# A change to a kernel

A Trainium2 kernel in Tile for eight cores. Each change is traced through the code before it is run; then its result is given, and at the end why.

## The inputs

From the reference program:

~~~python
D_MODEL = 2048
BATCH = 1
SEQ = 512
DEPTH = 1
P_DIM = 256
CHUNK = 64
MIX_WIDTH = D_MODEL
MLSTM_WIDTH = MIX_WIDTH // 2
MLSTM_HEADS = 8
MLSTM_HEAD_DIM = MLSTM_WIDTH // MLSTM_HEADS
QK_CONV = 4
POOL_WIDTH = MIX_WIDTH - MLSTM_WIDTH
POOL_WINDOWS = (2, 4, 8, 16)
POOL_GROUPS = len(POOL_WINDOWS)
POOL_GROUP_WIDTH = POOL_WIDTH // POOL_GROUPS
D_FF = 4 * D_MODEL
IN_COLS = 4 * MLSTM_WIDTH + 2 * MLSTM_HEADS + POOL_WIDTH
SPLITS = [MLSTM_WIDTH, 2 * MLSTM_WIDTH, 3 * MLSTM_WIDTH, 4 * MLSTM_WIDTH,
          4 * MLSTM_WIDTH + MLSTM_HEADS, 4 * MLSTM_WIDTH + 2 * MLSTM_HEADS]
EPS = 1e-6
kernel_name = "hybrid_mlstm_pool_stream_block"
_drawn_inputs = setup_float32
def setup_float32(seed: int = 0) -> dict:
    key = jax.random.key(0)
    ks = jax.random.split(key, 24)
    H = MLSTM_HEADS
    nrm = lambda k, shape, s: jax.random.normal(k, shape, jnp.float32) * s
    gain = lambda k, shape: 1.0 + 0.05 * jax.random.normal(k, shape, jnp.float32)
    f_bias = jnp.linspace(3.0, 6.0, H, dtype=jnp.float32)
    b_gates = jnp.concatenate([
        nrm(ks[3], (DEPTH, H), 0.1),
        f_bias[None, :] + nrm(ks[4], (DEPTH, H), 0.1)], axis=-1)
    return {
        "x": nrm(ks[0], (BATCH, SEQ, D_MODEL), 1.0),
        "p": nrm(ks[1], (DEPTH, BATCH, SEQ, P_DIM), 1.0),
        "w_in": nrm(ks[2], (DEPTH, D_MODEL, IN_COLS), D_MODEL ** -0.5),
        "b_gates": b_gates,
        "w_qk_conv": nrm(ks[5], (DEPTH, QK_CONV, 2 * MLSTM_WIDTH), QK_CONV ** -0.5),
        "g_mlstm": gain(ks[6], (DEPTH, MLSTM_WIDTH)),
        "w_pool": nrm(ks[7], (DEPTH, POOL_GROUPS, POOL_GROUP_WIDTH, POOL_GROUP_WIDTH), POOL_GROUP_WIDTH ** -0.5),
        "pool_scale": gain(ks[8], (DEPTH, POOL_WIDTH)),
        "w_out": nrm(ks[9], (DEPTH, MIX_WIDTH, D_MODEL), MIX_WIDTH ** -0.5),
        "g_mix_pre": gain(ks[10], (DEPTH, D_MODEL)),
        "g_mix_post": gain(ks[11], (DEPTH, D_MODEL)),
        "w_ff1": nrm(ks[12], (DEPTH, D_MODEL, D_FF), D_MODEL ** -0.5),
        "w_ff2": nrm(ks[13], (DEPTH, D_FF, D_MODEL), D_FF ** -0.5),
        "g_ff_pre": gain(ks[14], (DEPTH, D_MODEL)),
        "g_ff_post": gain(ks[15], (DEPTH, D_MODEL)),
        "w_ple_proj": nrm(ks[16], (DEPTH, P_DIM, D_MODEL), P_DIM ** -0.5),
        "w_ple_gate": nrm(ks[17], (DEPTH, D_MODEL, D_MODEL), D_MODEL ** -0.5),
        "g_ple_gate": gain(ks[18], (DEPTH, D_MODEL)),
        "g_ple_post": gain(ks[19], (DEPTH, D_MODEL)),
    }
def setup_float32(seed=0):
    import zlib
    import numpy as np
    out = dict(_drawn_inputs(seed))
    spreads = {}
    factors = {'g_mlstm': 3.085, 'g_ple_gate': 5.804}
    for name, (base, spread) in spreads.items():
        noise = np.random.default_rng([zlib.crc32(name.encode()), seed]).standard_normal(out[name].shape)
        drawn = base * np.exp(spread * noise) if base else spread * noise
        out[name] = __import__('jax').numpy.asarray(drawn.astype(out[name].dtype))
    for name, factor in factors.items():
        out[name] = (out[name] * factor).astype(out[name].dtype)
    return out
def setup_inputs():
    return {k: jnp.asarray(v).astype(jnp.bfloat16) for k, v in setup_float32(0).items()}
~~~

## The kernel

This version passes the check below.

~~~python
import numpy as np
import ml_dtypes
import concourse.bass as bass
import concourse.tile as tile
from concourse import mybir
BF = mybir.dt.bfloat16
F32 = mybir.dt.float32
ACT = mybir.ActivationFunctionType
ALU = mybir.AluOpType
ALL8 = ("core_a", "core_b", "hbm")
EPS = 1e-6
D = 2048
GRP = [list(range(8))]
WINDOWS = (2, 4, 8, 16)
def input_shard_spec():
    return {
        "w_ff1": (None, None, ALL8),
        "w_ff2": (None, ALL8, None),
    }
def const_f32():
    i = np.arange(128)
    ident = np.eye(128, dtype=np.float32)
    tri = np.concatenate([(i[:, None] <= i[None, :]).astype(np.float32), np.ones((128, 128), np.float32)], 1)
    grp = ((i[:, None] % 32) == (i[None, :] % 32)).astype(np.float32) / D
    return np.concatenate([ident, tri, grp], 1)
def const_bf():
    i = np.arange(128)
    ident = np.eye(128, dtype=np.float32)
    mask = np.where(i[:, None] <= i[None, :], 0.0, -1e30).astype(np.float32)
    j = np.arange(32)
    sel = [((j[None, :] // 16 == t) & (j[None, :] % 16 == i[:, None] % 16)).astype(np.float32) for t in range(2)]
    return np.concatenate([ident, mask] + sel, 1).astype(ml_dtypes.bfloat16)
def pool_table():
    i = np.arange(128)
    tabs = []
    for c in range(8):
        w = WINDOWS[c // 2]
        d = i[None, :] - i[:, None]
        band = ((d >= 0) & (d < w)).astype(np.float64)
        eye = np.eye(128)
        first = band / np.minimum(i + 1, w)[None, :] - eye
        diag = band / w - eye
        off = ((d + 128 >= 0) & (d + 128 < w)).astype(np.float64) / w
        tabs.append(np.concatenate([first, diag, off], 1))
    return np.concatenate(tabs, 0).astype(ml_dtypes.bfloat16)
def kernel(tc, ins, outs):
    nc = tc.nc
    out = outs[0]
    pid = nc.partition_id()
    PE, V, S, G, SP = nc.tensor, nc.vector, nc.scalar, nc.gpsimd, nc.sync
    cf_d = nc.inline_tensor(const_f32(), name="cf_tab")
    cb_d = nc.inline_tensor(const_bf(), name="cb_tab")
    pt_d = nc.inline_tensor(pool_table(), name="pool_tab")
    x2 = ins["x"][0]
    p2 = ins["p"][0, 0]
    w_in = ins["w_in"][0].rearrange("(kt p) c -> p kt c", p=128)
    w_out = ins["w_out"][0]
    w_ff1 = ins["w_ff1"][0].rearrange("(kt p) c -> p kt c", p=128)
    w_ff2 = ins["w_ff2"][0].rearrange("(kt p) c -> p kt c", p=128)
    w_gate = ins["w_ple_gate"][0].rearrange("(kt p) c -> p kt c", p=128)
    w_pp = ins["w_ple_proj"][0].rearrange("(kt p) c -> p kt c", p=128)
    S.preload_act_table_set("natural_log_exp_and_others")
    with (
        tc.sbuf_pool(name="fix", bufs=1) as fix,
        tc.sbuf_pool(name="reg", bufs=1) as reg,
        tc.sbuf_pool(name="wrk", bufs=2) as wrk,
        tc.sbuf_pool(name="snd", bufs=3) as sndp,
        tc.psum_pool(name="mm", bufs=4) as mmp,
        tc.psum_pool(name="tp", bufs=2) as tpp,
        tc.psum_pool(name="sm", bufs=2) as smp,
    ):
        def mm(name):
            return mmp.tile([128, 512], F32, name=name, tag="mm")
        def sm(shape, name):
            return smp.tile(shape, F32, name=name, tag="sm")
        KB = 1024
        xt = [reg.tile([128, D], BF, name=f"x{i}", offset=4 * KB * i) for i in range(4)]
        xnT = [reg.tile([128, 16, 256], BF, name=f"xnT{h}", offset=16 * KB + 8 * KB * h) for h in range(2)]
        wqk = reg.tile([128, 16, 256], BF, name="wqk", offset=32 * KB)
        wnat = reg.tile([128, 16, 400], BF, name="wnat", offset=40 * KB)
        junk = reg.tile([128, D], BF, name="junk", offset=40 * KB + 12800)
        FT0 = 40 * KB + 12800 + 4096
        wpp = reg.tile([128, 2, D], BF, name="wpp", offset=FT0)
        WO0 = FT0 + 8 * KB
        wop = reg.tile([128, 2, D], BF, name="wop", offset=WO0)
        F10 = WO0 + 8 * KB
        wf1 = reg.tile([128, 16, 1024], BF, name="wf1", offset=F10)
        cf = fix.tile([128, 512], F32, name="cf")
        cb = fix.tile([128, 320], BF, name="cb")
        rows = fix.tile([64, 128], BF, name="rows")
        bg = fix.tile([128, 16], BF, name="bg")
        gml = fix.tile([128, 128], BF, name="gml")
        ptab = fix.tile([128, 3, 128], BF, name="ptab")
        wpl = fix.tile([128, 256], BF, name="wpl")
        woh = fix.tile([128, D], BF, name="woh")
        xo = [fix.tile([128, 512], BF, name=f"xo{h}") for h in range(2)]
        po = [fix.tile([32, 256], BF, name=f"po{h}") for h in range(2)]
        gbc = {g: fix.tile([128, 512], BF, name="bc_" + g) for g in ("g_mix_post", "g_ff_post", "g_ple_post")}
        V.memset(rows[:], 0.0)
        for lt in range(2):
            SP.dma_start(out=xt[lt][:], in_=x2[128 * lt:128 * lt + 128, :])
        S.dma_start(out=cb[:], in_=cb_d[:, :])
        S.dma_start(out=rows[0:16, :], in_=ins["g_mix_pre"][0].rearrange("(r c) -> r c", c=128))
        S.dma_start(out=rows[16:32, :], in_=ins["g_ff_pre"][0].rearrange("(r c) -> r c", c=128))
        S.dma_start(out=rows[32:48, :], in_=ins["g_ple_gate"][0].rearrange("(r c) -> r c", c=128))
        for j in range(2):
            SP.dma_start(out=wqk[:, :, 128 * j:128 * j + 128], in_=w_in[:, :, bass.ds(pid * 128 + 1024 * j, 128)])
        G.dma_start(out=rows[48:52, :], in_=ins["w_qk_conv"][0][:, bass.ds(pid * 128, 128)])
        G.dma_start(out=rows[52:56, :], in_=ins["w_qk_conv"][0][:, bass.ds(pid * 128 + 1024, 128)])
        G.dma_start(
            out=rows[56:58, :],
            in_=ins["pool_scale"][0].rearrange("(r c) -> r c", c=128)[bass.ds((pid // 2) * 2, 2), :],
        )
        G.dma_start(out=cf[:], in_=cf_d[:, :])
        G.dma_start(out=bg[:], in_=ins["b_gates"][0:1, :].to_broadcast([128, 16]))
        G.dma_start(out=gml[:], in_=ins["g_mlstm"][0:1, bass.ds(pid * 128, 128)].to_broadcast([128, 128]))
        G.dma_start(out=ptab[:], in_=pt_d[bass.ds(pid * 128, 128), :].rearrange("p (a b) -> p a b", a=3))
        G.dma_start(out=wpl[:], in_=ins["w_pool"][0].rearrange("g c d -> (g c) d")[bass.ds(pid * 128, 128), :])
        for lt in range(2, 4):
            SP.dma_start(out=xt[lt][:], in_=x2[128 * lt:128 * lt + 128, :])
        SP.dma_start(out=wnat[:, :, 0:128], in_=w_in[:, :, bass.ds(pid * 128 + 2048, 128)])
        SP.dma_start(out=wnat[:, :, 128:144], in_=w_in[:, :, 4096:4112])
        SP.dma_start(out=wnat[:, :, 144:272], in_=w_in[:, :, bass.ds(pid * 128 + 4112, 128)])
        SP.dma_start(out=wnat[:, :, 272:400], in_=w_in[:, :, bass.ds(pid * 128 + 3072, 128)])
        SP.dma_start(out=wop[:], in_=w_out[bass.ds((pid // 2) * 256 + 1024, 256), :].rearrange("(k p) c -> p k c", p=128))
        SP.dma_start(out=woh[:], in_=w_out[bass.ds(pid * 128, 128), :])
        for h in range(2):
            for n in range(4):
                SP.dma_start(out=xo[h][32 * n:32 * n + 32, :], in_=x2[bass.ds(pid * 32 + 256 * h, 32), 512 * n:512 * n + 512])
            SP.dma_start(out=po[h][:], in_=p2[bass.ds(pid * 32 + 256 * h, 32), :])
        for gname in gbc:
            for n in range(4):
                SP.dma_start(out=gbc[gname][32 * n:32 * n + 32, :], in_=ins[gname][0:1, 512 * n:512 * n + 512].to_broadcast([32, 512]))
        SP.dma_start(out=wpp[:], in_=w_pp)
        for q in range(4):
            SP.dma_start(out=wf1[:, 4 * q:4 * q + 4, :], in_=w_ff1[:, 4 * q:4 * q + 4, :])
        identb, maskb = cb[:, 0:128], cb[:, 128:256]
        sel = [cb[:, 256:288], cb[:, 288:320]]
        identf, trif, grpf = cf[:, 0:128], cf[:, 128:384], cf[:, 384:512]
        onesq = fix.tile([128, 128], F32, name="onesq")
        V.memset(onesq[:], 1.0)
        epst = fix.tile([128, 1], F32, name="epst")
        V.memset(epst[:], EPS)
        gT = fix.tile([128, 64], F32, name="gT")
        gps = tpp.tile([128, 64], BF, name="gps", tag="tp")
        PE.transpose(gps[:], rows[:], cb[0:64, 0:64])
        V.tensor_copy(gT[:], gps[:])
        def rsqrt_col(dst, src, scale):
            S.activation(dst, src, ACT.Ln, bias=epst[:], scale=scale)
            S.activation(dst, dst, ACT.Exp, scale=-0.5)
        xrs = fix.tile([128, 4, 2], F32, name="xrs")
        RB = [wrk.tile([128, 256], F32, name=f"RB{h}", tag="rl") for h in range(2)]
        def x_tr(lt):
            h, l2 = lt // 2, lt % 2
            for b in range(2):
                tp = tpp.tile([128, 8, 128], BF, name="xtp", tag="tp")
                for k in range(8):
                    PE.transpose(tp[:, k, :], xt[lt][:, (8 * b + k) * 128:(8 * b + k) * 128 + 128], identb)
                V.tensor_tensor(
                    xnT[h][:, 8 * b:8 * b + 8, l2 * 128:l2 * 128 + 128], tp[:],
                    gT[:, 8 * b:8 * b + 8].unsqueeze(2).to_broadcast([128, 8, 128]), ALU.mult)
        def x_stat(lt):
            S.activation(junk[:], xt[lt][:], ACT.Square, accum_out=xrs[:, lt, 0:1])
            rsqrt_col(xrs[:, lt, 0:1], xrs[:, lt, 0:1], 1.0 / D)
            V.tensor_scalar(xrs[:, lt, 1:2], xrs[:, lt, 0:1], -1.0, None, ALU.mult)
        def x_bcast(h):
            ps = sm([128, 256], "rbp")
            for l2 in range(2):
                dg = wrk.tile([128, 128], F32, name="dg", bufs=1)
                V.tensor_scalar(dg[:], identf, xrs[:, 2 * h + l2, 0:1], None, ALU.mult)
                PE.matmul(ps[:, 128 * l2:128 * l2 + 128], lhsT=onesq[:], rhs=dg[:], start=True, stop=True)
            S.activation(RB[h][:], ps[:], ACT.Copy)
        qkr = fix.tile([128, 2, 3 + 512], F32, name="qkr")
        V.memset(qkr[:, :, 0:3], 0.0)
        qkT = fix.tile([128, 2, 512], BF, name="qkT")
        v1 = fix.tile([128, 4, 129], BF, name="v1")
        V.memset(v1[:, :, 128:129], 1.0)
        un = fix.tile([128, 4, 128], BF, name="un")
        acol = fix.tile([128, 4], F32, name="acol")
        carry = fix.tile([1, 2], F32, name="carry")
        Wp = fix.tile([128, D], BF, name="Wp")
        r1 = [fix.tile([128, 4, 2, 512], BF, name=f"rcv{h}") for h in range(2)]
        hna = [fix.tile([128, 8, 512], BF, name=f"hna{h}") for h in range(2)]
        def sigmoid_inplace(t):
            V.tensor_scalar(t, t, 1e18, 1.0, ALU.min, ALU.add)
            S.activation(t, t, ACT.Ln)
            S.activation(t, t, ACT.Exp, scale=-1.0)
        go = [wrk.tile([128, 2, 128], F32, name=f"go{h}", bufs=1) for h in range(2)]
        gcol = [wrk.tile([128, 2, 2], F32, name=f"gcol{h}", bufs=1) for h in range(2)]
        def qk_proj(h):
            c0 = 256 * h
            qk = mm("qk")
            for j in range(2):
                for kt in range(16):
                    PE.matmul(qk[:, 256 * j:256 * j + 256], lhsT=wqk[:, kt, 128 * j:128 * j + 128], rhs=xnT[h][:, kt, :],
                              start=(kt == 0), stop=(kt == 15))
            V.tensor_tensor(qkr[:, :, 3 + c0:3 + c0 + 256], qk[:].rearrange("p (j t) -> p j t", j=2),
                            RB[h][:].unsqueeze(1).to_broadcast([128, 2, 256]), ALU.mult)
            z = wrk.tile([128, 2, 256], F32, name="z", bufs=1)
            for j in range(2):
                w0 = 48 + 4 * j
                V.tensor_scalar(z[:, j, :], qkr[:, j, c0 + 3:c0 + 259], gT[:, w0 + 3:w0 + 4], None, ALU.mult)
                for k in range(3):
                    V.scalar_tensor_tensor(z[:, j, :], qkr[:, j, c0 + k:c0 + k + 256], gT[:, w0 + k:w0 + k + 1], z[:, j, :], ALU.mult, ALU.add)
            sg = wrk.tile([128, 2, 256], F32, name="sg", bufs=1)
            S.activation(sg[:], z[:], ACT.Exp, scale=-1.0)
            sigmoid_inplace(sg[:])
            V.tensor_tensor(qkT[:, :, c0:c0 + 256], z[:], sg[:], ALU.mult)
        def vg_proj(lt):
            h, l2 = lt // 2, lt % 2
            pn = mm("pn")
            for kt in range(16):
                PE.matmul(pn[:, 0:144], lhsT=xnT[h][:, kt, 128 * l2:128 * l2 + 128], rhs=wnat[:, kt, 0:144],
                          start=(kt == 0), stop=(kt == 15))
            gt = wrk.tile([128, 16], F32, name="gt")
            V.scalar_tensor_tensor(gt[:], pn[:, 128:144], xrs[:, lt, 0:1], bg[:], ALU.mult, ALU.add)
            V.tensor_copy(gcol[h][:, l2, 0:1], gt[:, bass.ds(pid, 1)])
            V.tensor_copy(gcol[h][:, l2, 1:2], gt[:, bass.ds(pid + 8, 1)])
            S.activation(v1[:, lt, 0:128], pn[:, 0:128], ACT.Copy, scale=xrs[:, lt, 0:1])
        def uo_proj(lt):
            h, l2 = lt // 2, lt % 2
            pn = mm("pn")
            for kt in range(16):
                PE.matmul(pn[:, 0:256], lhsT=xnT[h][:, kt, 128 * l2:128 * l2 + 128], rhs=wnat[:, kt, 144:400],
                          start=(kt == 0), stop=(kt == 15))
            V.tensor_scalar(un[:, lt, :], pn[:, 0:128], xrs[:, lt, 0:1], None, ALU.mult)
            g = go[h][:, l2, :]
            S.activation(g, pn[:, 128:256], ACT.Exp, scale=xrs[:, lt, 1:2])
            sigmoid_inplace(g)
            V.tensor_tensor(g, g, gml[:], ALU.mult)
        hT = [fix.tile([128, 2, 8, 16], BF, name=f"hT{h}") for h in range(2)]
        pT = [fix.tile([128, 2, 8, 16], BF, name=f"pT{h}") for h in range(2)]
        def perm_dst(t, l2):
            return t[:, :, 4 * l2:4 * l2 + 4, :].rearrange("p t s i -> p s t i")
        Mbs, Pts, nms, expms, hhs = [None] * 2, [None] * 2, [None] * 4, [None] * 2, [None] * 4
        def gate_rows(h):
            ax = wrk.tile([128, 2], F32, name="ax")
            lf = wrk.tile([128, 2], F32, name="lf")
            S.activation(ax[:], gcol[h][:, :, 1], ACT.Abs)
            S.activation(ax[:], ax[:], ACT.Exp, scale=-1.0)
            S.activation(ax[:], ax[:], ACT.Ln, bias=1.0)
            V.scalar_tensor_tensor(lf[:], gcol[h][:, :, 1], 0.0, ax[:], ALU.min, ALU.subtract)
            rp = sm([1, 512], "rp")
            PE.matmul(rp[:, 0:256], lhsT=lf[:, 0:1], rhs=trif[:, 0:256], start=True, stop=False)
            PE.matmul(rp[:, 128:256], lhsT=lf[:, 1:2], rhs=trif[:, 0:128], start=False, stop=True)
            for l2 in range(2):
                PE.matmul(rp[:, 256 + 128 * l2:384 + 128 * l2], lhsT=gcol[h][:, l2, 0:1], rhs=identf, start=True, stop=True)
            brow = wrk.tile([1, 256], F32, name="brow", bufs=1)
            Mrow = wrk.tile([1, 256], F32, name="Mrow", bufs=1)
            V.tensor_scalar(brow[:], rp[:, 0:256], 0.0 if h == 0 else carry[:, 0:1], None, ALU.add)
            ar = wrk.tile([1, 256], F32, name="ar", bufs=1)
            V.tensor_tensor(ar[:], rp[:, 256:512], brow[:], ALU.subtract)
            V.tensor_tensor_scan(Mrow[:], ar[:], ar[:], 0.0 if h == 0 else carry[:, 1:2], ALU.max, ALU.max)
            nM = wrk.tile([1, 256], F32, name="nM", bufs=1)
            V.tensor_scalar(nM[:], Mrow[:], -1.0, None, ALU.mult)
            bm = wrk.tile([1, 256], F32, name="bm", bufs=1)
            V.tensor_tensor(bm[:], brow[:], Mrow[:], ALU.add)
            if h == 0:
                V.tensor_copy(carry[:, 0:1], brow[:, 255:256])
                V.tensor_copy(carry[:, 1:2], Mrow[:, 255:256])
            return ar, nM, bm
        def gate_cols(h, ar, nM, bm):
            cp = sm([128, 4], "cp")
            for l2 in range(2):
                PE.matmul(cp[:, l2:l2 + 1], lhsT=ar[:, 128 * l2:128 * l2 + 128], rhs=onesq[0:1, 0:1], start=True, stop=True)
                PE.matmul(cp[:, 2 + l2:3 + l2], lhsT=bm[:, 128 * l2:128 * l2 + 128], rhs=onesq[0:1, 0:1], start=True, stop=True)
            V.tensor_copy(acol[:, 2 * h:2 * h + 2], cp[:, 0:2])
            expms[h] = wrk.tile([128, 2], F32, name="expm")
            S.activation(expms[h][:], cp[:, 2:4], ACT.Exp, scale=-1.0)
            Mb = mm("Mb")
            PE.matmul(Mb[:, 0:256], lhsT=onesq[0:1, :], rhs=nM[:], start=True, stop=True)
            PE.matmul(Mb[:, 256:512], lhsT=onesq[0:1, :], rhs=nM[:], start=True, stop=False)
            PE.matmul(Mb[:, 256:512].rearrange("p (a b) -> p a b", a=2), lhsT=identb,
                      rhs=maskb.unsqueeze(1).to_broadcast([128, 2, 128]), start=False, stop=True)
            Mbs[h] = Mb
        def scores(h):
            c0, Mb = 256 * h, Mbs[h]
            Pts[h] = []
            for jt in range(2 * h + 2):
                W = wrk.tile([128, 256], F32, name="W")
                sp = mm("sp")
                P = wrk.tile([128, 256], BF, name=f"P{jt}", bufs=1)
                lo = 0
                if jt < 2 * h:
                    S.activation(W[:], Mb[:, 0:256], ACT.Exp, bias=acol[:, jt:jt + 1])
                elif jt == 2 * h:
                    S.activation(W[:, 0:128], Mb[:, 256:384], ACT.Exp, bias=acol[:, jt:jt + 1])
                    S.activation(W[:, 128:256], Mb[:, 128:256], ACT.Exp, bias=acol[:, jt:jt + 1])
                else:
                    lo = 128
                    S.activation(W[:, 128:256], Mb[:, 384:512], ACT.Exp, bias=acol[:, jt:jt + 1])
                PE.matmul(sp[:, lo:256], lhsT=qkT[:, 1, 128 * jt:128 * jt + 128], rhs=qkT[:, 0, c0 + lo:c0 + 256], start=True, stop=True)
                V.scalar_tensor_tensor(P[:, lo:256], sp[:, lo:256], 128.0 ** -0.5, W[:, lo:256], ALU.mult, ALU.mult)
                Pts[h].append(P)
        def numer(lt):
            h, l2 = lt // 2, lt % 2
            nm = mm("nm")
            for jt in range(lt + 1):
                PE.matmul(nm[:, 0:129], lhsT=Pts[h][jt][:, 128 * l2:128 * l2 + 128], rhs=v1[:, jt, :], start=(jt == 0), stop=(jt == lt))
            dn = wrk.tile([128, 1], F32, name="dn")
            V.scalar_tensor_tensor(dn[:], nm[:, 128:129], -1.0, expms[h][:, l2:l2 + 1], ALU.mult, ALU.max)
            V.tensor_tensor(dn[:], nm[:, 128:129], dn[:], ALU.max)
            V.reciprocal(dn[:], dn[:])
            ss = wrk.tile([128, 1], F32, name="hss")
            jk = wrk.tile([128, 128], BF, name="jk")
            S.activation(jk[:], nm[:, 0:128], ACT.Square, scale=dn[:], accum_out=ss[:])
            rsqrt_col(ss[:], ss[:], 1.0 / 128)
            V.tensor_tensor(ss[:], ss[:], dn[:], ALU.mult)
            hh = wrk.tile([128, 128], BF, name="hh")
            V.scalar_tensor_tensor(hh[:], nm[:, 0:128], ss[:], go[h][:, l2, :], ALU.mult, ALU.mult)
            hhs[lt] = hh
        def h_tr(lt):
            h, l2 = lt // 2, lt % 2
            tp = tpp.tile([128, 128], BF, name="htp", tag="tp")
            PE.transpose(tp[:], hhs[lt][:], identb)
            V.tensor_copy(perm_dst(hT[h], l2), tp[:].rearrange("p (s t i) -> p s t i", s=4, t=2))
        def pooling(lt):
            h, l2 = lt // 2, lt % 2
            pp = mm("pp")
            PE.matmul(pp[:, 0:128], lhsT=un[:, lt, :], rhs=ptab[:, 0 if lt == 0 else 1, :], start=True, stop=(lt == 0))
            if lt > 0:
                PE.matmul(pp[:, 0:128], lhsT=un[:, lt - 1, :], rhs=ptab[:, 2, :], start=False, stop=True)
            S.activation(perm_dst(pT[h], l2), pp[:, 0:128].rearrange("p (s t i) -> p s t i", s=4, t=2), ACT.Copy)
        def make_wp():
            tp = tpp.tile([128, 2, 128], BF, name="wtp", tag="tp")
            wT = wrk.tile([128, 2, 128], BF, name="wT")
            for k in range(2):
                PE.transpose(tp[:, k, :], wpl[:, 128 * k:128 * k + 128], identb)
                V.tensor_scalar(wT[:, k, :], tp[:, k, :], gT[:, 56 + k:57 + k], None, ALU.mult)
            for n in range(4):
                ps = mm("wps")
                for k in range(2):
                    PE.matmul(ps[:], lhsT=wT[:, k, :], rhs=wop[:, k, 512 * n:512 * n + 512], start=(k == 0), stop=(k == 1))
                S.activation(Wp[:, 512 * n:512 * n + 512], ps[:], ACT.Copy)
        def exchange(h, produce, stream, between=None):
            between = between or {}
            with tc.collective(replica_groups=GRP, shared_outs=[r1[h][:]], sems=1, stream=stream) as cc:
                (sem,) = cc.sems
                total = 0
                for n in range(4):
                    snd = sndp.tile([128, 2, 512], BF, name="snd")
                    for t in range(2):
                        ps = mm("ps")
                        produce(n, t, ps)
                        if t == 0:
                            S.activation(snd[:, t, :], ps[:], ACT.Copy)
                        else:
                            V.tensor_copy(snd[:, t, :], ps[:])
                        if t == 1:
                            total += cc.remote_dma_broadcast_einops(
                                r1[h][:, n, :, :], snd[:], remote_sem=sem,
                                rearrange="R (S i) t f -> S (R i) t f", sizes={"i": 16})
                        if 2 * n + t in between:
                            between[2 * n + t]()
                cc.wait_inc(sem, total, acquire=[r1[h][:]])
        def gather(h, mine, stream):
            with tc.collective(replica_groups=GRP, shared_outs=[hna[h][:]], sems=1, stream=stream) as cc:
                (sem,) = cc.sems
                inc = cc.remote_dma_broadcast_einops(hna[h][:], mine, remote_sem=sem, repeat="R p f -> S p R f")
                cc.wait_inc(sem, inc, acquire=[hna[h][:]])
        def row_ms(src):
            jk = wrk.tile([128, 512], BF, name="rj", bufs=1)
            ss = wrk.tile([128, 1], F32, name="rss")
            S.activation(jk[:], src, ACT.Square, accum_out=ss[:])
            ps = sm([128, 1], "rps")
            PE.matmul(ps[:], lhsT=grpf, rhs=ss[:], start=True, stop=True)
            return ps
        hres = [fix.tile([128, 512], BF, name=f"hres{h}") for h in range(2)]
        hbf = [fix.tile([128, 512], BF, name=f"hbf{h}") for h in range(2)]
        st = [fix.tile([128, 8], F32, name=f"st{h}") for h in range(2)]
        def post_sum(h, gpost, mid=None):
            ps = mm("sum")
            for t in range(2):
                for n in range(4):
                    PE.matmul(ps[32 * n:32 * n + 32, :], lhsT=sel[t], rhs=r1[h][:, n, t, :], start=(t == 0), stop=(t == 1),
                              tile_position=(0, 32 * n))
            if mid:
                mid()
            ms = row_ms(ps[:])
            tmp = wrk.tile([128, 512], F32, name="tmp", tag="z", bufs=1)
            V.tensor_tensor(tmp[:], ps[:], gpost[:], ALU.mult)
            return tmp, ms
        def post_res(h, tmp, ms, resid, deferred):
            c = st[h]
            if deferred:
                S.activation(c[:, 3:4], ms[:], ACT.Ln, bias=epst[:], scale=c[:, 1:2])
                S.activation(c[:, 4:5], c[:, 3:4], ACT.Exp, scale=-0.5, bias=c[:, 2:3])
            else:
                rsqrt_col(c[:, 4:5], ms[:], 1.0)
            V.scalar_tensor_tensor(hbf[h][:], tmp[:], c[:, 4:5], resid, ALU.mult, ALU.add)
            V.scalar_tensor_tensor(hres[h][:], tmp[:], c[:, 4:5], resid, ALU.mult, ALU.add)
        def ff_stat(h):
            c, ms = st[h], row_ms(hres[h][:])
            S.activation(c[:, 0:1], ms[:], ACT.Ln, bias=epst[:], scale=1.0)
            S.activation(c[:, 1:2], c[:, 0:1], ACT.Exp, scale=-2.0)
            V.tensor_scalar(c[:, 2:3], c[:, 0:1], -1.0, None, ALU.mult)
        def gate_stat(h):
            c, ms = st[h], row_ms(hres[h][:])
            rsqrt_col(c[:, 5:6], ms[:], 1.0)
            V.tensor_scalar(c[:, 6:7], c[:, 5:6], -1.0, None, ALU.mult)
        def pre_tr(h, gcol0):
            tp = tpp.tile([128, 4, 4, 32], BF, name="hntp", tag="tp")
            for kk in range(4):
                PE.transpose(tp[:, kk, :, :].rearrange("p n t -> p (n t)"), hbf[h][:, 128 * kk:128 * kk + 128], identb)
            hn = wrk.tile([128, 4, 4, 32], BF, name="hn")
            V.tensor_tensor(hn[:], tp[:], gT[:, gcol0:gcol0 + 16].rearrange("p (n k) -> p k n", n=4).unsqueeze(3).to_broadcast([128, 4, 4, 32]), ALU.mult)
            return hn
        es = [fix.tile([128, 512], F32, name=f"es{h}") for h in range(2)]
        def make_e(h):
            tp = tpp.tile([128, 2, 32], BF, name="ptp", tag="tp")
            for k in range(2):
                PE.transpose(tp[:, k, :], po[h][:, 128 * k:128 * k + 128], cb[0:32, 0:32])
            pTt = wrk.tile([128, 2, 32], BF, name="pTt")
            V.tensor_copy(pTt[:], tp[:])
            ps = mm("eps")
            for k in range(2):
                for n in range(4):
                    PE.matmul(ps[32 * n:32 * n + 32, :], lhsT=pTt[:, k, :], rhs=wpp[:, k, 512 * n:512 * n + 512],
                              start=(k == 0), stop=(k == 1), tile_position=(0, 32 * n))
            V.tensor_copy(es[h][:], ps[:])
        def out_proj(h, between=None):
            def produce(n, t, ps):
                PE.matmul(ps[:], lhsT=hT[h][:, t, :, :].rearrange("p s i -> p (s i)"), rhs=woh[:, 512 * n:512 * n + 512], start=True, stop=False)
                PE.matmul(ps[:], lhsT=pT[h][:, t, :, :].rearrange("p s i -> p (s i)"), rhs=Wp[:, 512 * n:512 * n + 512], start=False, stop=True)
            exchange(h, produce, f"s{h}", between)
        ffT = [reg.tile([128, 8, 2, 8, 16], BF, name=f"ffT{h}", offset=FT0 + 4 * KB * h) for h in range(2)]
        wf2 = [reg.tile([128, D], BF, name=f"wf2_{k}", offset=4 * KB * k) for k in range(8)]
        wg = []
        for kt in range(16):
            off = 32 * KB + 4 * KB * kt if kt < 6 else WO0 + 4 * KB * (kt - 6) if kt < 8 else F10 + 4 * KB * (kt - 8)
            wg.append(reg.tile([128, D], BF, name=f"wg{kt}", offset=off))
        def load_gate(lo, hi):
            for kt in range(lo, hi):
                SP.dma_start(out=wg[kt][:], in_=w_gate[:, kt, :])
        def ff1(h, ht):
            hv = hna[h][:].rearrange("p R (k n t) -> p R k n t", k=4, n=4)
            ps = mm("f1")
            for kt in range(16):
                PE.matmul(ps[:, 0:256].rearrange("p (R t) -> p R t", R=8), lhsT=wf1[:, kt, 128 * ht:128 * ht + 128],
                          rhs=hv[:, :, kt % 4, kt // 4, :], start=(kt == 0), stop=(kt == 15))
            rl = wrk.tile([128, 256], F32, name="rl")
            S.activation(rl[:], ps[:, 0:256], ACT.Relu)
            rv = rl[:].rearrange("p (s t i) -> p s t i", s=8, t=2)
            V.tensor_tensor(ffT[h][:, ht, :, :, :].rearrange("p t s i -> p s t i"), rv, rv, ALU.mult)
        def ff2(h, between=None):
            def produce(n, t, ps):
                for ht in range(8):
                    PE.matmul(ps[:], lhsT=ffT[h][:, ht, t, :, :].rearrange("p s i -> p (s i)"), rhs=wf2[ht][:, 512 * n:512 * n + 512],
                              start=(ht == 0), stop=(ht == 7))
            exchange(h, produce, f"s{h}", between)
        def gate_mm(hn, ps, lo, hi):
            for kt in range(lo, hi):
                for n in range(4):
                    PE.matmul(ps[32 * n:32 * n + 32, :], lhsT=hn[:, kt % 4, kt // 4, :], rhs=wg[kt][:, 512 * n:512 * n + 512],
                              start=(kt == 0), stop=(kt == 15), tile_position=(0, 32 * n))
        def finish(h, ps):
            sg = wrk.tile([128, 512], F32, name="gsg", tag="sg", bufs=1)
            S.activation(sg[:], ps[:], ACT.Exp, scale=st[h][:, 6:7])
            sigmoid_inplace(sg[:])
            V.tensor_tensor(sg[:], sg[:], es[h][:], ALU.mult)
            ms = row_ms(sg[:])
            V.tensor_tensor(sg[:], sg[:], gbc["g_ple_post"][:], ALU.mult)
            c = st[h][:, 7:8]
            rsqrt_col(c, ms[:], 1.0)
            ob = wrk.tile([128, 512], BF, name="ob", bufs=1)
            V.scalar_tensor_tensor(ob[:], sg[:], c, hres[h][:], ALU.mult, ALU.add)
            gather(h, ob[:], f"s{h}")
            for n in range(4):
                SP.dma_start(
                    out=out[0, 256 * h:256 * h + 256, 512 * n:512 * n + 512].rearrange("(R t) f -> t R f", R=8),
                    in_=hna[h][32 * n:32 * n + 32, :, :])
        sched = tc.manual_schedule(engines={mybir.EngineType.PE})
        sched.__enter__()
        x_tr(0)
        x_stat(0)
        x_tr(1)
        x_stat(1)
        x_bcast(0)
        qk_proj(0)
        x_tr(2)
        x_tr(3)
        x_stat(2)
        x_stat(3)
        vg_proj(0)
        vg_proj(1)
        rowsA = gate_rows(0)
        x_bcast(1)
        uo_proj(0)
        gate_cols(0, *rowsA)
        uo_proj(1)
        scores(0)
        qk_proj(1)
        numer(0)
        numer(1)
        vg_proj(2)
        vg_proj(3)
        pooling(0)
        pooling(1)
        make_wp()
        h_tr(0)
        h_tr(1)
        rowsB = gate_rows(1)
        out_proj(0)
        gate_cols(1, *rowsB)
        uo_proj(2)
        scores(1)
        uo_proj(3)
        for k in range(8):
            SP.dma_start(out=wf2[k][:], in_=w_ff2[:, k, :])
        load_gate(0, 8)
        numer(2)
        numer(3)
        pooling(2)
        pooling(3)
        make_e(0)
        make_e(1)
        A = post_sum(0, gbc["g_mix_post"])
        h_tr(2)
        h_tr(3)
        post_res(0, *A, xo[0][:], False)
        hn = pre_tr(0, 16)
        gather(0, hn[:].rearrange("p k n t -> p (k n t)"), "s0")
        out_proj(1)
        ff_stat(0)
        for ht in range(8):
            if ht == 2:
                A = post_sum(1, gbc["g_mix_post"])
            if ht == 3:
                post_res(1, *A, xo[1][:], False)
                hn = pre_tr(1, 16)
                gather(1, hn[:].rearrange("p k n t -> p (k n t)"), "s1")
            if ht == 5:
                ff_stat(1)
            ff1(0, ht)
        for ht in range(8):
            ff1(1, ht)
        load_gate(8, 16)
        ff2(0)
        keep = {}
        def b0():
            keep["A"] = post_sum(0, gbc["g_ff_post"])
        def b1():
            post_res(0, *keep["A"], hres[0][:], True)
            keep["hn"] = pre_tr(0, 32)
        def b2():
            gate_stat(0)
        ff2(1, {2: b0, 3: b1, 4: b2})
        gA, gB = mm("gate"), mm("gate")
        gate_mm(keep["hn"], gA, 0, 8)
        A = post_sum(1, gbc["g_ff_post"], lambda: gate_mm(keep["hn"], gA, 8, 11))
        gate_mm(keep["hn"], gA, 11, 16)
        post_res(1, *A, hres[1][:], True)
        hn = pre_tr(1, 32)
        gate_mm(hn, gB, 0, 4)
        gate_stat(1)
        gate_mm(hn, gB, 4, 16)
        finish(0, gA)
        finish(1, gB)
        sched.__exit__(None, None, None)
~~~

## The check

Each version is built for the chip and then run in the instruction-level simulator with its race detector on. The run must end, and the outputs must be finite and agree with the reference within bounds. A version can fail by a data race, a semaphore race, a deadlock, NaN or inf, wrong values, a read of memory that it has not written, or a refusal by the build. The simulator fills memory that was never written with NaN and refuses most reads of bytes that still belong to an earlier tile. Tile gives a tile its slot at its first write; tiles of one tag take their slots in the order in which the code first writes them, while other ready work may be reordered; a deadlock over slots is found when the kernel is built.

## Change 1, to the kernel above

~~~diff
--- before.py
+++ after.py
@@ -87,7 +87,8 @@
         wf1 = reg.tile([128, 16, 1024], BF, name="wf1", offset=F10)
         cf = fix.tile([128, 512], F32, name="cf")
         cb = fix.tile([128, 320], BF, name="cb")
-        rows = fix.tile([64, 128], BF, name="rows")
+        rows = fix.tile([48, 128], BF, name="rows")
+        rows2 = fix.tile([16, 128], BF, name="rows2")
         bg = fix.tile([128, 16], BF, name="bg")
         gml = fix.tile([128, 128], BF, name="gml")
         ptab = fix.tile([128, 3, 128], BF, name="ptab")
@@ -96,41 +97,39 @@
         xo = [fix.tile([128, 512], BF, name=f"xo{h}") for h in range(2)]
         po = [fix.tile([32, 256], BF, name=f"po{h}") for h in range(2)]
         gbc = {g: fix.tile([128, 512], BF, name="bc_" + g) for g in ("g_mix_post", "g_ff_post", "g_ple_post")}
-        V.memset(rows[:], 0.0)
-        for lt in range(2):
+        V.memset(rows2[:], 0.0)
+        for lt in range(4):
             SP.dma_start(out=xt[lt][:], in_=x2[128 * lt:128 * lt + 128, :])
         S.dma_start(out=cb[:], in_=cb_d[:, :])
         S.dma_start(out=rows[0:16, :], in_=ins["g_mix_pre"][0].rearrange("(r c) -> r c", c=128))
         S.dma_start(out=rows[16:32, :], in_=ins["g_ff_pre"][0].rearrange("(r c) -> r c", c=128))
         S.dma_start(out=rows[32:48, :], in_=ins["g_ple_gate"][0].rearrange("(r c) -> r c", c=128))
+        G.dma_start(out=cf[:], in_=cf_d[:, :])
         for j in range(2):
             SP.dma_start(out=wqk[:, :, 128 * j:128 * j + 128], in_=w_in[:, :, bass.ds(pid * 128 + 1024 * j, 128)])
-        G.dma_start(out=rows[48:52, :], in_=ins["w_qk_conv"][0][:, bass.ds(pid * 128, 128)])
-        G.dma_start(out=rows[52:56, :], in_=ins["w_qk_conv"][0][:, bass.ds(pid * 128 + 1024, 128)])
+        G.dma_start(out=rows2[0:4, :], in_=ins["w_qk_conv"][0][:, bass.ds(pid * 128, 128)])
+        G.dma_start(out=rows2[4:8, :], in_=ins["w_qk_conv"][0][:, bass.ds(pid * 128 + 1024, 128)])
         G.dma_start(
-            out=rows[56:58, :],
+            out=rows2[8:10, :],
             in_=ins["pool_scale"][0].rearrange("(r c) -> r c", c=128)[bass.ds((pid // 2) * 2, 2), :],
         )
-        G.dma_start(out=cf[:], in_=cf_d[:, :])
         G.dma_start(out=bg[:], in_=ins["b_gates"][0:1, :].to_broadcast([128, 16]))
         G.dma_start(out=gml[:], in_=ins["g_mlstm"][0:1, bass.ds(pid * 128, 128)].to_broadcast([128, 128]))
         G.dma_start(out=ptab[:], in_=pt_d[bass.ds(pid * 128, 128), :].rearrange("p (a b) -> p a b", a=3))
         G.dma_start(out=wpl[:], in_=ins["w_pool"][0].rearrange("g c d -> (g c) d")[bass.ds(pid * 128, 128), :])
-        for lt in range(2, 4):
-            SP.dma_start(out=xt[lt][:], in_=x2[128 * lt:128 * lt + 128, :])
+        for h in range(2):
+            for n in range(4):
+                G.dma_start(out=xo[h][32 * n:32 * n + 32, :], in_=x2[bass.ds(pid * 32 + 256 * h, 32), 512 * n:512 * n + 512])
+            G.dma_start(out=po[h][:], in_=p2[bass.ds(pid * 32 + 256 * h, 32), :])
+        for gname in gbc:
+            for n in range(4):
+                G.dma_start(out=gbc[gname][32 * n:32 * n + 32, :], in_=ins[gname][0:1, 512 * n:512 * n + 512].to_broadcast([32, 512]))
         SP.dma_start(out=wnat[:, :, 0:128], in_=w_in[:, :, bass.ds(pid * 128 + 2048, 128)])
         SP.dma_start(out=wnat[:, :, 128:144], in_=w_in[:, :, 4096:4112])
         SP.dma_start(out=wnat[:, :, 144:272], in_=w_in[:, :, bass.ds(pid * 128 + 4112, 128)])
         SP.dma_start(out=wnat[:, :, 272:400], in_=w_in[:, :, bass.ds(pid * 128 + 3072, 128)])
         SP.dma_start(out=wop[:], in_=w_out[bass.ds((pid // 2) * 256 + 1024, 256), :].rearrange("(k p) c -> p k c", p=128))
         SP.dma_start(out=woh[:], in_=w_out[bass.ds(pid * 128, 128), :])
-        for h in range(2):
-            for n in range(4):
-                SP.dma_start(out=xo[h][32 * n:32 * n + 32, :], in_=x2[bass.ds(pid * 32 + 256 * h, 32), 512 * n:512 * n + 512])
-            SP.dma_start(out=po[h][:], in_=p2[bass.ds(pid * 32 + 256 * h, 32), :])
-        for gname in gbc:
-            for n in range(4):
-                SP.dma_start(out=gbc[gname][32 * n:32 * n + 32, :], in_=ins[gname][0:1, 512 * n:512 * n + 512].to_broadcast([32, 512]))
         SP.dma_start(out=wpp[:], in_=w_pp)
         for q in range(4):
             SP.dma_start(out=wf1[:, 4 * q:4 * q + 4, :], in_=w_ff1[:, 4 * q:4 * q + 4, :])
@@ -141,10 +140,16 @@
         V.memset(onesq[:], 1.0)
         epst = fix.tile([128, 1], F32, name="epst")
         V.memset(epst[:], EPS)
-        gT = fix.tile([128, 64], F32, name="gT")
-        gps = tpp.tile([128, 64], BF, name="gps", tag="tp")
-        PE.transpose(gps[:], rows[:], cb[0:64, 0:64])
-        V.tensor_copy(gT[:], gps[:])
+        gT = fix.tile([128, 48], F32, name="gT")
+        gT2 = fix.tile([128, 16], F32, name="gT2")
+        def cols1():
+            gps = tpp.tile([128, 48], BF, name="gps", tag="tp")
+            PE.transpose(gps[:], rows[:], cb[0:48, 0:48])
+            V.tensor_copy(gT[:], gps[:])
+        def cols2():
+            gps = tpp.tile([128, 16], BF, name="gps2", tag="tp")
+            PE.transpose(gps[:], rows2[:], cb[0:16, 0:16])
+            V.tensor_copy(gT2[:], gps[:])
         def rsqrt_col(dst, src, scale):
             S.activation(dst, src, ACT.Ln, bias=epst[:], scale=scale)
             S.activation(dst, dst, ACT.Exp, scale=-0.5)
@@ -187,21 +192,20 @@
             S.activation(t, t, ACT.Exp, scale=-1.0)
         go = [wrk.tile([128, 2, 128], F32, name=f"go{h}", bufs=1) for h in range(2)]
         gcol = [wrk.tile([128, 2, 2], F32, name=f"gcol{h}", bufs=1) for h in range(2)]
-        def qk_proj(h):
+        def qk_mm(h, j, qk):
+            for kt in range(16):
+                PE.matmul(qk[:, 256 * j:256 * j + 256], lhsT=wqk[:, kt, 128 * j:128 * j + 128], rhs=xnT[h][:, kt, :],
+                          start=(kt == 0), stop=(kt == 15))
+        def qk_post(h, qk):
             c0 = 256 * h
-            qk = mm("qk")
-            for j in range(2):
-                for kt in range(16):
-                    PE.matmul(qk[:, 256 * j:256 * j + 256], lhsT=wqk[:, kt, 128 * j:128 * j + 128], rhs=xnT[h][:, kt, :],
-                              start=(kt == 0), stop=(kt == 15))
             V.tensor_tensor(qkr[:, :, 3 + c0:3 + c0 + 256], qk[:].rearrange("p (j t) -> p j t", j=2),
                             RB[h][:].unsqueeze(1).to_broadcast([128, 2, 256]), ALU.mult)
             z = wrk.tile([128, 2, 256], F32, name="z", bufs=1)
             for j in range(2):
-                w0 = 48 + 4 * j
-                V.tensor_scalar(z[:, j, :], qkr[:, j, c0 + 3:c0 + 259], gT[:, w0 + 3:w0 + 4], None, ALU.mult)
+                w0 = 4 * j
+                V.tensor_scalar(z[:, j, :], qkr[:, j, c0 + 3:c0 + 259], gT2[:, w0 + 3:w0 + 4], None, ALU.mult)
                 for k in range(3):
-                    V.scalar_tensor_tensor(z[:, j, :], qkr[:, j, c0 + k:c0 + k + 256], gT[:, w0 + k:w0 + k + 1], z[:, j, :], ALU.mult, ALU.add)
+                    V.scalar_tensor_tensor(z[:, j, :], qkr[:, j, c0 + k:c0 + k + 256], gT2[:, w0 + k:w0 + k + 1], z[:, j, :], ALU.mult, ALU.add)
             sg = wrk.tile([128, 2, 256], F32, name="sg", bufs=1)
             S.activation(sg[:], z[:], ACT.Exp, scale=-1.0)
             sigmoid_inplace(sg[:])
@@ -326,7 +330,7 @@
             wT = wrk.tile([128, 2, 128], BF, name="wT")
             for k in range(2):
                 PE.transpose(tp[:, k, :], wpl[:, 128 * k:128 * k + 128], identb)
-                V.tensor_scalar(wT[:, k, :], tp[:, k, :], gT[:, 56 + k:57 + k], None, ALU.mult)
+                V.tensor_scalar(wT[:, k, :], tp[:, k, :], gT2[:, 8 + k:9 + k], None, ALU.mult)
             for n in range(4):
                 ps = mm("wps")
                 for k in range(2):
@@ -429,9 +433,10 @@
         for kt in range(16):
             off = 32 * KB + 4 * KB * kt if kt < 6 else WO0 + 4 * KB * (kt - 6) if kt < 8 else F10 + 4 * KB * (kt - 8)
             wg.append(reg.tile([128, D], BF, name=f"wg{kt}", offset=off))
-        def load_gate(lo, hi):
-            for kt in range(lo, hi):
-                SP.dma_start(out=wg[kt][:], in_=w_gate[:, kt, :])
+        loads = [(wf2[k], w_ff2[:, k, :]) for k in range(8)] + [(wg[k], w_gate[:, k, :]) for k in range(16)]
+        def load_next():
+            dst, src = loads.pop(0)
+            S.dma_start(out=dst[:], in_=src)
         def ff1(h, ht):
             hv = hna[h][:].rearrange("p R (k n t) -> p R k n t", k=4, n=4)
             ps = mm("f1")
@@ -440,6 +445,7 @@
                           rhs=hv[:, :, kt % 4, kt // 4, :], start=(kt == 0), stop=(kt == 15))
             rl = wrk.tile([128, 256], F32, name="rl")
             S.activation(rl[:], ps[:, 0:256], ACT.Relu)
+            load_next()
             rv = rl[:].rearrange("p (s t i) -> p s t i", s=8, t=2)
             V.tensor_tensor(ffT[h][:, ht, :, :, :].rearrange("p t s i -> p s t i"), rv, rv, ALU.mult)
         def ff2(h, between=None):
@@ -469,51 +475,51 @@
                 SP.dma_start(
                     out=out[0, 256 * h:256 * h + 256, 512 * n:512 * n + 512].rearrange("(R t) f -> t R f", R=8),
                     in_=hna[h][32 * n:32 * n + 32, :, :])
-        sched = tc.manual_schedule(engines={mybir.EngineType.PE})
+        PEO = mybir.EngineType.PE
+        ACO = mybir.EngineType.Activation
+        sched = tc.manual_schedule(engines={PEO})
         sched.__enter__()
-        x_tr(0)
-        x_stat(0)
-        x_tr(1)
-        x_stat(1)
+        cols1()
+        for lt in range(4):
+            x_tr(lt)
+            x_stat(lt)
         x_bcast(0)
-        qk_proj(0)
-        x_tr(2)
-        x_tr(3)
-        x_stat(2)
-        x_stat(3)
+        cols2()
+        qk0 = mm("qk")
+        qk_mm(0, 0, qk0)
+        qk_mm(0, 1, qk0)
+        qk_post(0, qk0)
+        x_bcast(1)
         vg_proj(0)
         vg_proj(1)
+        qk1 = mm("qk")
+        qk_mm(1, 0, qk1)
         rowsA = gate_rows(0)
-        x_bcast(1)
+        qk_mm(1, 1, qk1)
+        gate_cols(0, *rowsA)
+        vg_proj(2)
+        scores(0)
         uo_proj(0)
-        gate_cols(0, *rowsA)
+        qk_post(1, qk1)
         uo_proj(1)
-        scores(0)
-        qk_proj(1)
         numer(0)
+        vg_proj(3)
         numer(1)
-        vg_proj(2)
-        vg_proj(3)
+        rowsB = gate_rows(1)
+        h_tr(0)
         pooling(0)
+        make_wp()
         pooling(1)
-        make_wp()
-        h_tr(0)
         h_tr(1)
-        rowsB = gate_rows(1)
         out_proj(0)
         gate_cols(1, *rowsB)
         uo_proj(2)
         scores(1)
         uo_proj(3)
-        for k in range(8):
-            SP.dma_start(out=wf2[k][:], in_=w_ff2[:, k, :])
-        load_gate(0, 8)
         numer(2)
         numer(3)
         pooling(2)
         pooling(3)
-        make_e(0)
-        make_e(1)
         A = post_sum(0, gbc["g_mix_post"])
         h_tr(2)
         h_tr(3)
@@ -521,6 +527,11 @@
         hn = pre_tr(0, 16)
         gather(0, hn[:].rearrange("p k n t -> p (k n t)"), "s0")
         out_proj(1)
+        make_e(0)
+        make_e(1)
+        sched.__exit__(None, None, None)
+        sched = tc.manual_schedule(engines={PEO, ACO})
+        sched.__enter__()
         ff_stat(0)
         for ht in range(8):
             if ht == 2:
@@ -534,8 +545,7 @@
             ff1(0, ht)
         for ht in range(8):
             ff1(1, ht)
-        load_gate(8, 16)
-        ff2(0)
+        ff2(0, {k: load_next for k in range(8)})
         keep = {}
         def b0():
             keep["A"] = post_sum(0, gbc["g_ff_post"])
~~~

### Trace

1. The hunks in order.
 - `rows` shrinks to 48 rows; `rows2` has 16.
 - The `rows2` memset stays on V; all four `xt` loads lead on SP; `cf`, `xo`, `po` and `gbc` use G.
 - `gT` becomes 48 columns, `gT2` 16, filled in `cols1`/`cols2` (PSUM tag `tp`).
 - `qk_proj` splits into `qk_mm` and `qk_post` (tag `mm`), reading `gT2`; `make_wp` reads `gT2[:, 8 + k]`.
 - `load_gate` becomes a 24-entry `loads` list popped by `load_next` on S, called from `ff1` and `ff2(0)`.
 - The schedule is reordered, `make_e` moves, and a second manual schedule adds Activation.

2. Does every byte of `rows` have a writer? The three S loads cover 0:16, 16:32 and 32:48, exactly 48 rows. For `rows2`, `V.memset(rows2[:], 0.0)` covers 16 rows and the G loads overwrite 0:4, 4:8 and 8:10. Rows 10 to 15 stay zero. The transpose operands are [48,128] with a 48×48 identity and [16,128] with 16×16, giving [128,48] and [128,16] in BF, the input dtype. Both stay inside one PSUM bank, with even unit-step runs. Closed.

3. Are the column indices still right? Convolution column 48+4j+k becomes 4j+k, maximum 7; pool column 56+k becomes 8+k, so 8 and 9. The remaining `gT` reads are 0:16, 16:32 and 32:48, all inside 48. `cols1()` precedes `x_tr(0)`, and `cols2()` precedes `qk_post(0, qk0)` and `make_wp()`. No read precedes its writer.

4. Do the DMAs on G form legal accesses? They only move data between HBM and SBUF, without a cast. The destinations are `xo[h]` in four 32-row blocks, `po` with 32 rows and `gbc` in four blocks. All are fully written. A repeated source is allowed by the DMA page of the Trainium skill. The readers are `make_e`, `post_sum` and `post_res`, ordered by Tile's dependencies.

5. Does SBUF overflow? `reg` ends at 74240+32768 = 107008 bytes. The `fix` tiles before the change sum to about 70972, `wrk` to about 24600 and `snd` to 6144: about 208700 of about 212,800. `rows` remains 256 bytes per partition and `rows2` adds 256. `gT`+`gT2` is 192+64 = 256, as before. About 4000 bytes remain, before small padding on tiles such as `carry` and `epst`; some twenty pads below 32 bytes each fit.

6. Split projection: `qk_mm(1, 0, qk1)` fills columns 0:256, `gate_rows(0)` intervenes, then `qk_mm(1, 1, qk1)` starts on columns 256:512 of the same bank. Does the second start destroy the first? The Trainium skill's PSUM page states that `first_mm` clears bits and not data. The j=0 group ended at kt=15, so nothing accumulates there again. `qk_post` reads after both. Closed.

7. Slots of `mm` (4): qk0, pn, pn, qk1, Mb, pn(vg 2), sp, sp, pn(uo 0), then `qk_post(1)`. Held together are qk1 and Mb, leaving two slots for pn and the two sp tiles. If the slots went round as a ring, the second sp would want qk1's slot. Its reader is the V multiply, needing only qk1 and `RB[1]`, both produced earlier by PE and ACT. V is not manually ordered, and `z` was released by `qk_post(0)`. That read can run, so neither allocation forms a cycle.

8. First-phase producers. `scores(0)` reads `qkT` columns 0:256 from `qk_post(0)`. `numer(0)` follows both `uo_proj(0)` and `uo_proj(1)`, so `go[0]` is complete. `gate_rows(1)` follows `vg_proj(2)` and `vg_proj(3)`, so `gcol[1]` is complete. `pooling(1)` needs `un` 0 and 1: written. `scores(1)` follows `qk_post(1)` and `gate_cols(1)`. The single-buffer `ar`, `nM`, `bm` of half 0 are consumed in `gate_cols(0)` before `gate_rows(1)`. `hh` (2 buffers) is read by `h_tr(0)` and `h_tr(1)` before `numer(2)`. All hold.

9. Loads: count and timing. `ff1(0, 0..7)` pops wf2[0..7]; `ff1(1, 0..7)` pops wg[0..7]; `ff2(0, {0..7})` pops wg[8..15]. That is 24 of 24. The first wf2 read is in `ff2(0)` and the first wg read in `gate_mm`, both after their pops.

10. Overlays. wf2[0] at 0 covers x0, wf2[7] ends at 32 KiB covering xnT; their last reads are `x_stat` and `uo_proj(3)`. wg[0..5] span 32768 to 57344, over wqk, wnat and part of junk (53760 to 57856). The last reads are `qk_mm(1, 1)` and `uo_proj(3)`, and junk's last use is `x_stat(3)`. wg[6..7] cover wop (66048 to 74240), last read in `make_wp`. wg[8..15] cover wf1 exactly; `ff1(1, 7)` precedes the pop in `ff2(0)`. `ffT` over wpp (57856 to 66048) follows `make_e`, which now stands before `ff1`. Every old accessor is earlier in code, so Tile's release wait has a satisfiable source.

11. Can in-order ACT block? A queued load on S waits for earlier readers. In `ff1` it follows that trip's Relu, not preceding its own producer. In `ff2(0)` trip 0, wg[8] waits for PE's `ff1(1, 7)`, already ahead in PE order. In `ff2(1)` trip 2, `b0` makes ACT wait on `r1[0]`; each peer's ff2(0) sends precede that point. The three `snd` slots return when the sends have read them; peers last read `r1[1]` in `post_sum(1)` at ht=2, earlier in everyone's order. With PE and ACT both in code order, no wait points forward.

12. Slots under that order: at the end gA, gB and sum occupy three `mm` slots. `tmp` (tag `z`, one buffer) is read in `b1` before `post_sum(1)` writes it. The two-buffer `rl`, formerly RB, was last read as RB in `qk_post(1)`. `sm` never holds more than two results. No slot cycle appears.

13. Weighing: no race, unwritten read or refused operand was found. The riskiest access is wg[8] overwriting wf1 from the ACT queue during `ff2(0)`; it closes because `ff1(1, ht)` ends before `ff2(0, {k: load_next ...})` in both ordered engines. Remaining doubt lies in DMA issue inside a collective under ACT's manual order. The forecast is a pass.

Verdict before the run: it passes the check (chance of passing: 84 in 100).

### Result

The version passed the check.

## Why change 1 passed

A near version read memory that it had not written, or went out of bounds:

~~~text
concourse.bass_interp.WorkerFailure: Worker process crashed during simulation: 1 (exit code 1), 2 (exit code 1), 3 (exit code 1), 4 (exit code 1), 5 (exit code 1), 6 (exit code 1), 7 (exit code 1), 8 (exit code 1)
Worker 1 raised RuntimeError: Attempt to read data for sbuf tensor go0_225 (id: 52) accessed memory that's uninitialized
(The other workers' errors are in this exception's `raised`, and on stderr.)
~~~

From that version to this one:

~~~diff
--- before.py
+++ after.py
@@ -500,10 +500,10 @@
         vg_proj(2)
         scores(0)
+        uo_proj(0)
         qk_post(1, qk1)
+        uo_proj(1)
+        numer(0)
         vg_proj(3)
-        numer(0)
         numer(1)
-        uo_proj(0)
-        uo_proj(1)
         rowsB = gate_rows(1)
         h_tr(0)
~~~

The place where the near version broke is the order between the gate tiles `go` and their reader. `numer(lt)` multiplies by `go[h][:, l2, :]`, and only `uo_proj(lt)` writes that slice, through `S.activation(g, pn[:, 128:256], ACT.Exp, scale=xrs[:, lt, 1:2])`, `sigmoid_inplace(g)` and the product with `gml`.

Tile builds dependencies from accesses in the order the code makes them, so a read coded ahead of its write has no producer to wait for. In the near version `numer(0)` and `numer(1)` stood before `uo_proj(0)` and `uo_proj(1)`. The message names exactly this tile: `go0_225` "accessed memory that's uninitialized".

The passing order puts `uo_proj(0)` after `scores(0)`, `uo_proj(1)` after `qk_post(1, qk1)`, and only then `numer(0)`, with `numer(1)` later. Half 1 keeps the same property: `uo_proj(2)` and `uo_proj(3)` precede `numer(2)` and `numer(3)`. The deciding rule, that unwritten memory reads as a fault, comes from the stated check and the message.

The other moved producers also precede their readers: `cols2()` before `qk_post(0, qk0)`, and `vg_proj(3)` before `gate_rows(1)`. The 24 entries of `loads` are popped by 16 `ff1` calls and 8 slots of `ff2(0)`.

On a chip. No chip run of this version is shown, and a pass in the simulator leaves that open.

The trace in hindsight. The forecast was right. Step 8 decided it, by placing both `uo_proj` calls before `numer(0)`. Step 13 names another access as riskiest, but the `go` order is where the near version broke.

Step 7 holds: its order of the `mm` tiles is the code's, and `qk_post(0, qk0)`, the reader of `qk0`, stands in the code before `qk1` and `Mb` are written. Step 4's list of readers is short by one: `finish` also reads `gbc["g_ple_post"]`. Tile orders that read behind the same loads, so the step's conclusion stands.

Step 5 rests on "about 70972" and "about 24600", sums whose terms it does not list; a recount of the tiles gives 70972 and 24552 bytes, and the build settles that space suffices. The pass also settles, for the simulator, the doubt about `load_next` on the Activation queue inside the collective.

To carry over. When calls are reordered in a hand-ordered schedule, list each tile a moved call reads, as `numer` reads `go`, and check that the call writing that slice stands earlier in the code.
